# A change to a kernel

A Trainium2 kernel in Tile for eight cores. Each change is traced through the code before it is run; then its result is given, and at the end why.

## The inputs

From the reference program:

~~~python
D_MODEL = 1024
BATCH = 1
SEQ = 2048
DEPTH = 1
PLE_DIM = 256
EXPAND = 2
D_MIX = EXPAND * D_MODEL
GLA_WIDTH = D_MIX // 2
GLA_HEADS = 4
GLA_KEY_WIDTH = GLA_WIDTH // 2
GLA_HEAD_K = GLA_KEY_WIDTH // GLA_HEADS
GLA_HEAD_V = GLA_WIDTH // GLA_HEADS
GLA_GATE_RANK = 16
GLA_GATE_NORMALIZER = 16.0
GLA_CHUNK = 64
SSD_WIDTH = D_MIX - GLA_WIDTH
SSD_HEAD_DIM = 64
SSD_HEADS = SSD_WIDTH // SSD_HEAD_DIM
SSD_GROUPS = 2
SSD_HEADS_PER_GROUP = SSD_HEADS // SSD_GROUPS
SSD_STATE = 128
SSD_CONV = 4
SSD_CHUNK = 64
SSD_CONV_DIM = SSD_WIDTH + 2 * SSD_GROUPS * SSD_STATE
EPS = 1e-6
SPLIT_SIZES = (GLA_KEY_WIDTH, GLA_KEY_WIDTH, GLA_WIDTH, GLA_WIDTH, GLA_GATE_RANK, SSD_WIDTH, SSD_CONV_DIM, SSD_HEADS)
D_IN_PROJ = sum(SPLIT_SIZES)
kernel_name = 'hymba_gla_ssd_hybrid_block'
_first_inputs = setup_float32
_narrow_inputs = setup_float32
~~~

The reference program's inputs, by name, type and shape, before any split over the cores:

~~~text
x: bfloat16 [1, 2048, 1024]
p: bfloat16 [1, 1, 2048, 256]
norm_w: bfloat16 [1, 1024]
w_in: bfloat16 [1, 1024, 5664]
gla_gate_up: bfloat16 [1, 16, 512]
gla_gate_b: bfloat16 [1, 512]
gla_norm_w: bfloat16 [1, 256]
conv_w: bfloat16 [1, 4, 1536]
conv_b: bfloat16 [1, 1536]
dt_bias: bfloat16 [1, 16]
a_log: bfloat16 [1, 16]
d_skip: bfloat16 [1, 16]
ssd_norm_w: bfloat16 [1, 1024]
w_out: bfloat16 [1, 2048, 1024]
w_pe: bfloat16 [1, 256, 1024]
w_pe_gate: bfloat16 [1, 1024, 1024]
pe_norm_w: bfloat16 [1, 1024]
final_norm_w: bfloat16 [1024]
~~~

## The kernel

This version passes the check below. Parts that the changes do not touch are left out, as marked.

~~~python
import numpy as np
import ml_dtypes
import concourse.bass as bass
from concourse import mybir
from concourse.libnrt import PhysicalAddress, get_dma_mask_from_physical, logical_to_physical_core_id
from concourse.kernels.custom_comms.operand import DstId, remote_transfer
BF = mybir.dt.bfloat16
F32 = mybir.dt.float32
AF = mybir.ActivationFunctionType
OP = mybir.AluOpType
AX = ("core_a", "core_b", "hbm")
EPS = 1e-6
ALL = [list(range(8))]
def input_shard_spec():
    return {"x": (None, AX, None), "p": (None, None, AX, None)}
def _consts():
    t = np.arange(128)
    ident = np.eye(128)
    m1 = (t[:, None] > t[None, :]).astype(np.float32)
    m2 = (t[:, None] <= t[None, :]).astype(np.float32)
    lo = (t <= 63).astype(np.float32)
    m2c = m2 - lo[:, None]
    ones = np.ones((128, 128))
    ext = np.stack([np.ones(128), lo], 1)
    return np.concatenate([ident, m1, m2, m2c, ones, ext], 1).astype(ml_dtypes.bfloat16)
def _plan(parity):
    phys = [logical_to_physical_core_id(lg, parity, trn_type="TRN2") for lg in range(128)]
    out = {}
    for lg, ps in enumerate(phys):
# ... lines 30 to 42 left out
        out[ps] = (rank, peers, masks, to_root)
    return out
def kernel(tc, ins, outs):
    nc = tc.nc
    V, S, G, T, SY = nc.vector, nc.scalar, nc.gpsimd, nc.tensor, nc.sync
# ... lines 48 to 51 left out
    with ExitStack() as es:
# ... lines 53 to 57 left out
        ddp = es.enter_context(tc.tile_pool(name="ddp", bufs=1, space=bass.MemoryType.DRAM))
        pj = es.enter_context(tc.psum_pool(name="pj", bufs=4))
        pw = es.enter_context(tc.psum_pool(name="pw", bufs=2))
        def pst(shape, dt=F32):
            return pj.tile(shape, dt, name="ps", tag="pj")
        ident_t = cp.tile([128, 128], BF, name="ident")
        cst = cp.tile([128, 514], BF, name="cst")
# ... lines 65 to 67 left out
        x = cp.tile([128, 2, 1024], BF, name="x")
        win = ins["w_in"][0].rearrange("(k p) n -> p k n", p=128)
        wv = [wp.tile([128, 8, 512], BF, name="wv0", offset=2 * 8192)]
        vec = lambda n: ins[n][0].rearrange("(b p) -> b p", p=128)
        rown = cp.tile([8, 128], BF, name="rown")
# ... lines 73 to 77 left out
        for k in range(0, 8, 2):
            SY.dma_start(out=wv[0][:, k:k + 2], in_=win[:, k:k + 2, 1024:1536])
        nhalf = cp.tile([128, 4], F32, name="nhalf")
        G.memset(nhalf[:], -0.5)
        epsc = cp.tile([128, 4], F32, name="epsc")
        G.memset(epsc[:], EPS)
        wrm = cp.tile([128, 512], BF, name="wrm")
        V.memset(wrm[:], 1.0)
        rowc = cp.tile([60, 128], BF, name="rowc")
        rowm = cp.tile([18, 128], BF, name="rowm")
        gup = cp.tile([17, 512], BF, name="gup")
        warm = cp.tile([128, 4], F32, name="warm")
        dtb = cp.tile([128, 16], BF, name="dtb")
        alg = cp.tile([128, 16], BF, name="alg")
        w_sm = cp.tile([128, 8, 32], BF, name="w_sm")
        def wload(src, name, slot):
            w = wp.tile([128, 8, 512], BF, name=name, offset=slot * 8192)
            SY.dma_start(out=w[:], in_=src)
            return w
        wk = wp.tile([128, 8, 512], BF, name="wk", offset=0)
        def wk_load(hf):
            SY.dma_start(out=wk[:, :, hf * 256:(hf + 1) * 256], in_=win[:, :, 512 + hf * 256:768 + hf * 256])
        wk_load(0)
        SY.dma_start(out=w_sm[:, :, 0:16], in_=win[:, :, 3072:3088])
        SY.dma_start(out=w_sm[:, :, 16:32], in_=win[:, :, 5648:5664])
        SY.dma_start(out=gup[0:16, :], in_=ins["gla_gate_up"][0])
        SY.dma_start(out=gup[16:17, :], in_=ins["gla_gate_b"][0:1, :])
        wk_load(1)
        SY.dma_start(out=cst[:], in_=cst_d[:, 128:642])
        SY.dma_start(out=dtb[:], in_=ins["dt_bias"][0:1, :].partition_broadcast(128))
        SY.dma_start(out=alg[:], in_=ins["a_log"][0:1, :].partition_broadcast(128))
        SY.dma_start(out=rowc[0:48, :], in_=ins["conv_w"][0].rearrange("j (b p) -> (j b) p", p=128))
        SY.dma_start(out=rowc[48:60, :], in_=vec("conv_b"))
        wx = [None] * 3
        def xload(i):
            wx[i] = wload(win[:, :, 4112 + i * 512:4112 + (i + 1) * 512], f"wx{i}", (4, 5, 1)[i])
        xload(0)
        wv.append(wload(win[:, :, 1536:2048], "wv1", 3))
        dsk = cp.tile([128, 16], BF, name="dsk")
        SY.dma_start(out=dsk[:], in_=ins["d_skip"][0:1, :].partition_broadcast(128))
        SY.dma_start(out=rowm[0:8, :], in_=vec("pe_norm_w"))
        SY.dma_start(out=rowm[8:16, :], in_=vec("ssd_norm_w"))
        SY.dma_start(out=rowm[16:18, :], in_=vec("gla_norm_w"))
        swr = cp.tile([128, 1024], BF, name="swr")
        gwr = cp.tile([128, 256], BF, name="gwr")
        fnw = cp.tile([128, 1024], BF, name="fnw")
        uT = cp.tile([128, 8, 260], BF, name="uT")
        pows = {}
        def rstd(ss, n, w, tag):
            rs = tq.tile([128, w], F32, name="rs" + tag, tag=f"rs{w}")
            G.tensor_tensor(ss[0:n, 0:w], ss[0:n, 0:w], epsc[0:n, 0:w], op=OP.add)
            pows[tag] = G.tensor_tensor(rs[0:n, :], ss[0:n, 0:w], nhalf[0:n, 0:w], op=OP.pow)
            return rs
        def sumsq(srcs, n, width, tag):
            ss = tq.tile([128, 4], F32, name="ss" + tag, tag="ss", bufs=4)
            for i, s_ in enumerate(srcs):
                junk = tp.tile([128, 1024], BF, name="junk", tag="jk", bufs=2)
                S.activation(junk[0:n, 0:s_.shape[-1]], s_, AF.Square, scale=width ** -0.5, accum_out=ss[0:n, i:i + 1])
            return ss
        coln = cp.tile([128, 8], F32, name="coln")
        colc = cp.tile([128, 60], F32, name="colc")
        colm = cp.tile([128, 18], F32, name="colm")
        nw, pnw, sw, gw = coln[:], colm[:, 0:8], colm[:, 8:16], colm[:, 16:18]
        def columns(rows, n, *dsts):
            pc = pst([128, 1024], BF)
            T.transpose(pc[:, 0:n], rows[:], ident[0:n, 0:n])
            for d, lo, hi in dsts:
                op = V.tensor_copy(d[:], pc[:, lo:hi])
            return op
        order = tc.manual_schedule(engines={mybir.EngineType.Activation, mybir.EngineType.DVE, mybir.EngineType.Pool,
                                            mybir.EngineType.PE})
        order.__enter__()
        uh = cp.tile([3, 1024], BF, name="uh")
        zero = cp.tile([3, 1024], BF, name="zero")
# ... lines 152 to 154 left out
        gl = cp.tile([17, 256], BF, name="gl")
        G.memset(gl[:], 1.0)
        an = cp.tile([128, 16], F32, name="an")
        S.activation(warm[:], nhalf[:], AF.Softplus)
        wps = pw.tile([128, 1024], F32, name="psw", tag="pw")
        def warm_up(n):
            for _ in range(n):
                T.matmul(wps[:, 0:512], wrm[:, 0:128], wrm[:], start=True, stop=True)
        xTn = wp.tile([128, 8, 256], BF, name="xTn", offset=6 * 8192)
        v = cp.tile([128, 2, 1024], BF, name="v")
        rss, sss = [], []
        junks = [tp.tile([128, 1024], BF, name="junk", tag="jk", bufs=2) for c in range(2)]
        own = lambda k: uT[:, k, 4:260]
        tok = lambda k, c: uT[:, k, 4 + c * 128:132 + c * 128]
        def square(c):
            ss = tq.tile([128, 4], F32, name=f"ssx{c}", tag="ss", bufs=4)
            n = (512, 1024)[c]
            S.activation(junks[c][:, 0:n], x[:, c, 0:n], AF.Square, scale=1.0 / 32, accum_out=ss[:, 0:1])
            if c == 0:
                V.scalar_tensor_tensor(junks[c][:, 512:1024], x[:, c, 512:1024], 1.0 / 1024, x[:, c, 512:1024],
                                       op0=OP.mult, op1=OP.mult, accum_out=ss[:, 1:2])
            sss.append(ss)
        def mean(c):
            ss = sss[c]
            if c == 0:
                V.tensor_scalar(ss[:, 1:2], ss[:, 1:2], ss[:, 0:1], EPS, op0=OP.add, op1=OP.add)
            else:
                V.tensor_scalar(ss[:, 1:2], ss[:, 0:1], EPS, None, op0=OP.add)
            rs = tq.tile([128, 1], F32, name=f"rsx{c}", tag="rs1")
            G.tensor_tensor(rs[:], ss[:, 1:2], nhalf[:, 0:1], op=OP.pow)
            rss.append(rs)
        def x_turn(c):
            pss_ = []
            for lo, hi in ((0, 5), (5, 8)):
                ps = pst([128, hi - lo, 128], BF)
                for k in range(lo, hi):
                    T.transpose(ps[:, k - lo, :], x[:, c, k * 128:(k + 1) * 128], ident)
                pss_.append(ps)
            return pss_
        def x_evac(c, pss_):
            ts = slice(c * 128, c * 128 + 128)
            V.tensor_tensor(xTn[:, 0:5, ts], pss_[0][:], nw[:, 0:5].unsqueeze(2).to_broadcast([128, 5, 128]), op=OP.mult)
            for k in range(5, 8):
                S.activation(xTn[:, k, ts], pss_[1][:, k - 5, :], AF.Copy, scale=nw[:, k:k + 1])
        vps = {}
        def vfirst(c, *ks):
            if c not in vps:
                vps[c] = pst([128, 512])
            for k in ks:
                T.matmul(vps[c][:], xTn[:, k, c * 128:c * 128 + 128], wv[0][:, k, :], start=(k == 0), stop=(k == 7))
            if ks[-1] == 7:
                S.activation(v[:, c, 0:512], vps[c][:], AF.Copy, scale=rss[c][:])
        dgs, rps = {}, {}
        def r_diag(c):
            dg = dgs[c] = tp.tile([128, 2, 128], BF, name=f"dg{c}", tag="gt", bufs=4)
            V.tensor_scalar(dg[:, 0], ident, rss[c][:], None, op0=OP.mult)
            V.scalar_tensor_tensor(dg[:, 1], ident, rss[c][:], dg[:, 0], op0=OP.mult, op1=OP.subtract)
        def r_spread(c):
            rps[c] = pst([128, 128])[:] if c else wps[:, 512:640]
            for i in range(2):
                T.matmul(rps[c], wrm[:, 0:128], dgs[c][:, i], start=(i == 0), stop=(i == 1))
        def u_of(c, lo):
            V.tensor_tensor(uT[:, lo:lo + 4, 4 + c * 128:132 + c * 128], xTn[:, lo:lo + 4, c * 128:c * 128 + 128],
                            rps[c].unsqueeze(1).to_broadcast([128, 4, 128]), op=OP.mult)
# ... lines 219 to 243 left out
        uedge = tp.tile([128, 1024], BF, name="uedge", tag="t2")
# ... lines 245 to 254 left out
        ec.wait_inc(ec.sems[0], 2, acquire=[uh[:]], expected_ns=2500)
        edge.__exit__(None, None, None)
        seg = [wp.tile([128, 2, 16, 64], F32, name=f"seg{c}", offset=(7 + c) * 8192) for c in range(2)]
        for c in range(2):
            G.memset(seg[c][64:128, 0], 0.0)
        cbias = lambda b: colc[:, 48 + b:49 + b]
        kmm = [None] * 8
        def kproj(n):
            for _ in range(n):
                h, k = divmod(len(kmm), 8)
                kmm.append(T.matmul(kps[:, h // 2, h % 2, :], wk[:, k, h * 128:(h + 1) * 128], own(k), start=(k == 0), stop=(k == 7)))
        kps = pw.tile([128, 1024], F32, name="psw", tag="pw")[:].rearrange("p (a h t) -> p a h t", a=2, h=2)
        psm = pw.tile([128, 1024], F32, name="psw", tag="pw")[:, 0:64].rearrange("p (c h) -> p c h", c=2)
# ... lines 268 to 273 left out
        glt = cp.tile([128, 2, 16], BF, name="glt")
        V.tensor_copy(glt[:], psm[:, :, 0:16])
        dv = cp.tile([128, 2, 16], F32, name="dv")
        dt = cp.tile([128, 2, 16], F32, name="dt")
        abf = cp.tile([128, 2, 16], BF, name="abf")
        la = cp.tile([128, 2, 512], BF, name="la")
# ... lines 280 to 293 left out
        V.scalar_tensor_tensor(abf[:], dt[:], -1.0, an[:].unsqueeze(1).to_broadcast([128, 2, 16]),
                               op0=OP.mult, op1=OP.mult)
        order.__exit__(None, None, None)
        early = tc.manual_schedule(engines={mybir.EngineType.PE, mybir.EngineType.SP})
        early.__enter__()
        columns(rowc, 60, (colc, 0, 60))
        kproj(8)
        ee = cp.tile([128, 2, 4, 256], BF, name="ee", tag="ee")
        eq, ek = ee[:, 0], ee[:, 1]
        gx = cp.tile([128, 2, 4, 2], F32, name="gx")
        psx = pst([128, 2, 4, 2])
        for c in range(2):
            for h in range(4):
                T.matmul(psx[:, c, h, :], la[:, c, h * 128:(h + 1) * 128], ext, start=True, stop=True)
        V.tensor_scalar(gx[:], psx[:], -1.0 / 16, None, op0=OP.mult)
        psc = pw.tile([128, 1024], F32, name="psw", tag="pw")
        for c in range(2):
# ... lines 311 to 315 left out
        g_lm = cp.tile([128, 2, 4], F32, name="g_lm")
        g_el = cp.tile([128, 2, 4], F32, name="g_el")
        g_em = cp.tile([128, 2, 4], F32, name="g_em")
        g_c1 = cp.tile([128, 4], F32, name="g_c1")
        V.tensor_tensor(g_lm[:], gx[:, :, :, 0], gx[:, :, :, 1], op=OP.subtract)
        S.activation(g_lm[:], g_lm[:], AF.Exp)
        S.activation(g_el[:], gx[:, :, :, 0], AF.Exp)
        S.activation(g_em[:], gx[:, :, :, 1], AF.Exp)
        V.tensor_tensor(g_c1[:], g_el[:, 0, :], g_em[:, 1, :], op=OP.mult)
        kproj(8)
        ps = pst([128, 8, 4], BF)
        for k in range(8):
            T.transpose(ps[:, k, 0:3], uh[0:3, k * 128:(k + 1) * 128], ident[0:3, 0:3])
        V.tensor_tensor(uT[:, :, 1:4], ps[:, :, 0:3], nw.unsqueeze(2).to_broadcast([128, 8, 3]), op=OP.mult)
        pct = pst([128, 256])
        for c in range(2):
            T.matmul(pct[0:16, c * 128:(c + 1) * 128], abf[:, c, :], m2, start=True, stop=True)
        xload(2)
        cumt = cp.tile([16, 256], F32, name="cumt")
        V.tensor_copy(cumt[:], pct[0:16, :])
        cum_d = ddp.tile([2, 2, 1024], F32, name="cum_d")
        SY.dma_start(out=cum_d[:].rearrange("c f (h i) -> h c f i", h=16), in_=cumt[:].rearrange("h (c f i) -> h c f i", c=2, f=2))
        def seg_load(c):
            SY.dma_start(out=seg[c][0:64].rearrange("p f h i -> p (f h i)"),
                         in_=cum_d[c:c + 1].rearrange("c f n -> c (f n)").partition_broadcast(64))
            SY.dma_start(out=seg[c][64:128, 1].rearrange("p h i -> p (h i)"), in_=cum_d[c, 1:2, :].partition_broadcast(64))
        xload(1)
        seg_load(0)
        pid = SY.partition_id()
        psd = pst([128, 112])
        T.matmul(psd[:, 96:112], ones, abf[:, 0, :], start=True, stop=False)
        T.matmul(psd[:, 96:112], ones, abf[:, 1, :], start=False, stop=True)
        T.matmul(psd[:, 0:16], m1, abf[:, 0, :], start=True, stop=True)
        T.matmul(psd[:, 16:32], ones, abf[:, 1, :], start=True, stop=True)
        T.matmul(psd[:, 32:48], m1, abf[:, 1, :], start=True, stop=True)
        T.matmul(psd[:, 48:64], m2, abf[:, 0, :], start=True, stop=True)
        T.matmul(psd[:, 64:80], m2, abf[:, 1, :], start=True, stop=True)
        T.matmul(psd[:, 80:96], ones, abf[:, 0, :], start=True, stop=True)
        wd = cp.tile([128, 7, 16], F32, name="wd")
        wd_exp = S.activation(wd[:], psd[:].rearrange("p (a h) -> p a h", a=7), AF.Exp)
        tc.add_manual_dep(S.activation(warm[:, 1:2], nhalf[:, 0:1], AF.Silu).ins, wd_exp.ins.name, mybir.DependencyInfo(
            mybir.DependencyClass.Sync, mybir.DependencyReason.DATA), reason="order")
        ncj = cp.tile([128, 2, 16], F32, name="ncj")
        V.tensor_scalar(ncj[:], psd[:, 48:80].rearrange("p (c h) -> p c h", c=2), -1.0, None, op0=OP.mult)
        ecum = lambda c: wd[:, 3 + c, :]
        ecl = wd[:, 5, :]
        V.tensor_tensor(wd[:, 0, :], wd[:, 0, :], dt[:, 0, :], op=OP.mult)
        V.tensor_tensor(wd[:, 2, :], wd[:, 2, :], dt[:, 1, :], op=OP.mult)
        kd = cp.tile([128, 4, 256], BF, name="kd")
        for hp in range(2):
            V.tensor_tensor(kd[:, hp * 2:hp * 2 + 2, :], kps[:, hp], ek[:, hp * 2:hp * 2 + 2, :], op=OP.mult)
        W = cp.tile([128, 2, 2, 8, 128], BF, name="W", tag="W")
        def after(op, *others):
            for other in others:
                tc.add_manual_dep(op.ins, other.ins.name, mybir.DependencyInfo(
                    mybir.DependencyClass.Sync, mybir.DependencyReason.DATA), reason="order")
            return op
        def seg_diff(c, g):
            part = seg[c][:, :, g * 8:g * 8 + 8, :]
            G.tensor_tensor(part, part, ncj[:, c, g * 8:g * 8 + 8].unsqueeze(1).unsqueeze(3).to_broadcast([128, 2, 8, 64]), op=OP.add)
        def seg_min(c, g):
            part = seg[c][:, :, g * 8:g * 8 + 8, :]
            return V.tensor_scalar(part, part, 0.0, None, op0=OP.min)
        def seg_exp(c, g):
            return S.activation(W[:, c, g].rearrange("p h (f i) -> p f h i", f=2), seg[c][:, :, g * 8:g * 8 + 8, :], AF.Exp)
        xb = cp.tile([128, 12, 256], BF, name="xb", tag="Q")
        def xbc(b):
            ps = pst([128, 512])
            for k in range(8):
                T.matmul(ps[:, 0:259], wx[b // 4][:, k, (b % 4) * 128:(b % 4 + 1) * 128], uT[:, k, 1:260],
                         start=(k == 0), stop=(k == 7))
            acc = dp.tile([128, 256], F32, name="acc", tag="acc")
            first = S.activation(acc[:], ps[:, 0:256], AF.Identity, scale=colc[:, b:b + 1], bias=cbias(b))
            for j in range(1, 4):
                op = V.scalar_tensor_tensor(xb[:, b, :] if j == 3 else acc[:], ps[:, j:256 + j],
                                            colc[:, j * 12 + b:j * 12 + b + 1], acc[:], op0=OP.mult, op1=OP.add)
            return first, op
        ksc = cp.tile([128, 2, 4, 128], BF, name="ksc", tag="S")
        kt = cp.tile([128, 2, 4, 128], BF, name="kt")
        def ktok(i):
            c = i
            G.tensor_tensor(ksc[:, i], kd[:, :, c * 128:(c + 1) * 128], g_lm[:, c, :].unsqueeze(2).to_broadcast([128, 4, 128]),
                            op=OP.mult)
            SY.dma_start_transpose(out=kt[:, i], in_=ksc[:, i].rearrange("p h t -> p (h t)"))
        def vproj(c, q):
            ps, fs = pst([128, 512]), slice(512 + q * 256, 768 + q * 256)
            for k in range(8):
                T.matmul(ps[:, 0:256], tok(k, c), wv[1][:, k, q * 256:q * 256 + 256], start=(k == 0), stop=(k == 7))
            return S.copy(v[:, c, fs], ps[:, 0:256])
        xs = cp.tile([128, 8, 2, 128], BF, name="xs")
        btok = cp.tile([128, 2, 2, 128], BF, name="btok")
        bct = cp.tile([128, 4, 256], BF, name="bct")
        cbm = cp.tile([128, 2, 2, 128], BF, name="cbm")
        cb_last = []
        def cb_mm():
            cb = pst([128, 512])
            ps = cb[:].rearrange("p (c g i) -> p c g i", c=2, g=2)
            for c in range(2):
                for g in range(2):
                    cb_last[:] = [T.matmul(ps[:, c, g, :], bct[:, g, c * 128:(c + 1) * 128],
                                           bct[:, 2 + g, c * 128:(c + 1) * 128], start=True, stop=True)]
            return cb
        def cb_scores(cb):
            op = V.tensor_tensor(cbm[:].rearrange("p c g i -> p (c g) i"), cb[:].rearrange("p (a i) -> p a i", a=4),
                            m2.unsqueeze(1).to_broadcast([128, 4, 128]), op=OP.mult)
            return op
        def w_mult(c):
            for g in range(2):
                last = V.tensor_tensor(W[:, c, g], W[:, c, g], cbm[:, c, g, :].unsqueeze(1).to_broadcast([128, 8, 128]),
                                       op=OP.mult)
            return last
        def xs_tok(hf):
            SY.dma_start_transpose(out=xs[:, hf * 4:hf * 4 + 4].rearrange("p b c q -> p (b c) q"),
                                   in_=xb[:, hf * 4:hf * 4 + 4, :].rearrange("p b t -> p (b t)"))
        for g in range(2):
            seg_diff(0, g)
        for b in range(3):
            xbc(b)
        vproj(0, 0)
        ktok(0)
        ktok(1)
        xbc(3)
        xq, _ = xbc(8)
        after(S.activation(xb[:, 0:4, :], xb[:, 0:4, :], AF.Silu), xq)
        xs_tok(0)
        seg_load(1)
        wq = wp.tile([128, 8, 512], BF, name="wq", offset=6 * 8192)
        SY.dma_start(out=wq[:, :, 0:256], in_=win[:, :, 0:256])
        xbc(9)
        vproj(0, 1)
        xbc(4)
        xbc(5)
        xq, _ = xbc(6)
        after(S.activation(bct[:, 0:2], xb[:, 8:10, :], AF.Silu), xq)
        SY.dma_start_transpose(out=btok[:].rearrange("p g c n -> p (g c) n"), in_=bct[:, 0:2, :].rearrange("p g t -> p (g t)"))
        SY.dma_start(out=wq[:, :, 256:512], in_=win[:, :, 256:512])
        wg = [wp.tile([128, 8, 512], BF, name="wg0", offset=0)]
        SY.dma_start(out=wg[0][:, 0:2], in_=win[:, 0:2, 2048:2560])
        xbc(7)
        vproj(1, 0)
        xq, _ = xbc(10)
        after(S.activation(xb[:, 4:8, :], xb[:, 4:8, :], AF.Silu), xq)
        vproj(1, 1)
        acc, conv = xbc(11)
        early.__exit__(None, None, None)
        early = tc.manual_schedule(engines={mybir.EngineType.PE, mybir.EngineType.SP, mybir.EngineType.DVE,
                                            mybir.EngineType.Activation})
        early.__enter__()
        xs_tok(1)
        SY.dma_start(out=wg[0][:, 2:8], in_=win[:, 2:8, 2048:2560])
        wg.append(wload(win[:, :, 2560:3072], "wg1", 1))
        SY.dma_start(out=gwr[:], in_=ins["gla_norm_w"][0:1, :].partition_broadcast(128))
        wz = [wp.tile([128, 8, 512], BF, name=f"wz{i}", offset=(4 + i) * 8192) for i in range(2)]
        after(columns(rowm, 18, (colm, 0, 18)), conv)
        st32 = cp.tile([128, 8, 131], F32, name="st", tag="S")
        st, dec = st32[:].bitcast(BF), st32[:, :, 128:131]
        g_dec = cp.tile([128, 4], F32, name="g_dec")
        V.tensor_tensor(g_dec[:], g_el[:, 0, :], g_el[:, 1, :], op=OP.mult)
        for i in range(2):
            V.tensor_copy(dec[:, i::2, 0], g_dec[:])
        V.tensor_copy(dec[:, :, 1:3], wd[:, 6, :].rearrange("p (r s) -> p r s", s=2))
        xr = lambda c: xs[:, :, c, :].rearrange("p b (s q) -> p b s q", s=2)
        pair = lambda a: a.rearrange("p (b s q) -> p b s q", s=2, q=64)
        perh = lambda a: a.rearrange("p (b s) -> p b s", s=2).unsqueeze(3).to_broadcast([128, a.shape[-1] // 2, 2, 64])
        bc16 = lambda a: a.unsqueeze(2).to_broadcast([128, 16, 64])
        sdec = wp.tile([128, 1024], F32, name="sdec", offset=2 * 8192)
        xe = cp.tile([128, 3, 1024], BF, name="xe", tag="R")
        def xe_of(e, i, hf):
            hs = slice(hf * 8, hf * 8 + 8)
            return e.tensor_tensor(pair(xe[:, i, hf * 512:(hf + 1) * 512]), xr(i // 2)[:, hf * 4:hf * 4 + 4], perh(wd[:, i, hs]),
                                   op=OP.mult)
        xe_of(G, 0, 0)
        xe_of(G, 2, 0)
        for g in range(2):
            seg_diff(1, g)
        seg_min(0, 0)
        hv = lambda a: a.rearrange("p (r q) -> p r q", r=2)
        s0m = cp.tile([128, 4, 256], BF, name="s0m")
        s0s = cp.tile([128, 1024], BF, name="s0s")
        pss = {}
        def ssd_state(c, g):
            gs = slice(g * 512, (g + 1) * 512)
            ps = pss[c, g] = p1[:, c * 512:c * 512 + 512] if g else pst([128, 512])[:]
            T.matmul(ps, btok[:, g, c, :], xe[:, 2 * c, gs], start=True, stop=True)
        def state_dec(e, g):
            gs, hs = slice(g * 512, (g + 1) * 512), slice(g * 8, g * 8 + 8)
            op = e.tensor_tensor(sdec[:, gs].rearrange("p (h q) -> p h q", h=8), pss[0, g].rearrange("p (h q) -> p h q", h=8),
                                 wd[:, 1, hs].unsqueeze(2).to_broadcast([128, 8, 64]), op=OP.mult)
            return op
        def state_sum(g):
            return V.tensor_tensor(st[:, g * 4:g * 4 + 4, 128:256], pss[1, g].rearrange("p (r q) -> p r q", r=4),
                            sdec[:, g * 512:(g + 1) * 512].rearrange("p (r q) -> p r q", r=4), op=OP.add)
        p0, p1 = (pw.tile([128, 1024], F32, name="psw", tag="pw") for _ in range(2))
        loc = cp.tile([128, 1024], F32, name="loc")
        qps = []
        qmm = []
        def qproj(n):
            for _ in range(n):
                h, k = divmod(len(qmm), 8)
                if k == 0 and h % 2 == 0:
                    qps.append(pst([128, 2, 256]))
                qmm.append(T.matmul(qps[-1][:, h % 2, :], wq[:, k, h * 128:(h + 1) * 128], own(k), start=(k == 0), stop=(k == 7)))
        for h in range(4):
            hs = slice(h * 256, (h + 1) * 256)
            if h == 2:
                qproj(4)
# ... lines 522 to 525 left out
        ssd_state(1, 0)
        locs = [S.copy(loc[:, ls], p1[:, ls]) for ls in (slice(0, 512), slice(512, 1024))]
        after(locs[0], acc)
        def st_gla(h):
            hs = slice(h * 256, (h + 1) * 256)
            return V.scalar_tensor_tensor(st[:, 2 * h:2 * h + 2, 0:128], hv(p0[:, hs]), g_el[:, 1, h:h + 1], hv(loc[:, hs]),
                                          op0=OP.mult, op1=OP.add)
        for h in range(4):
            s0m_ = S.activation(s0m[:, h, :], p0[:, h * 256:(h + 1) * 256], AF.Copy, scale=g_em[:, 1, h:h + 1])
        xe_of(G, 0, 1)
        xe_of(G, 2, 1)
        for h in range(4):
            op = st_gla(h)
        after(SY.dma_start(out=wz[0][:, 0:4], in_=win[:, 0:4, 3088:3600]), op)
        S.copy(s0s[:, 0:512], pss[0, 0])
        S.activation(bct[:, 2:4], xb[:, 10:12, :], AF.Silu)
        state_dec(V, 0)
        state_sum(0)
        seg_min(0, 1)
        qproj(18)
        ssd_state(0, 1)
        ssd_state(1, 1)
        s0s1 = S.copy(s0s[:, 512:1024], pss[0, 1])
        cbs = cb_mm()
        state_dec(V, 1)
        last = state_sum(1)
        early.__exit__(None, None, None)
        late = tc.manual_schedule(engines={mybir.EngineType.PE, mybir.EngineType.DVE, mybir.EngineType.SP, mybir.EngineType.Pool})
        late.__enter__()
        for g in range(2):
            behind = after(seg_min(1, g), last)
        cb_scores(cbs)
        qd = cp.tile([128, 4, 256], BF, name="qd")
        wo_d = ins["w_out"][0].rearrange("(a k p) n -> a p k n", a=2, p=128)
        wo0 = wp.tile([128, 8, 512], BF, name="wo00", offset=7 * 8192)
        after(SY.dma_start(out=wz[0][:, 4:8], in_=win[:, 4:8, 3088:3600]), behind)
        SY.dma_start(out=wz[1][:], in_=win[:, :, 3600:4112])
        SY.dma_start(out=swr[:], in_=ins["ssd_norm_w"][0:1, :].partition_broadcast(128))
        wo = [[wo0], []]
        def qdec(hp):
            V.scalar_tensor_tensor(qd[:, hp * 2:hp * 2 + 2, :], qps[hp][:], 128.0 ** -0.5, eq[:, hp * 2:hp * 2 + 2, :],
                                   op0=OP.mult, op1=OP.mult)
        qdec(0)
        qdec(1)
        segs = [after(seg_exp(c, g), s0m_, s0s1) for c in range(2) for g in range(2)]
        rc32 = cp.tile([128, 8, 131], F32, name="rc", tag="Q")
        rc = rc32[:].bitcast(BF)
        pre = cp.tile([128, 8, 256], BF, name="pre", tag="P")
        pin_s = cp.tile([128, 8, 256], BF, name="pin_s")
        G.memset(pre[:, 0, :], 0.0)
        sc = cp.tile([128, 2, 4, 128], BF, name="sc")
        G.memset(sc[64:128, :, :, 0:64], 0.0)
        xch = tc.collective(replica_groups=ALL, shared_outs=[rc32[:], pin_s[:]], sems=2)
        xc = xch.__enter__()
        def alltoall(sem, dst, src):
            for arm in tc.SwitchCoreId([mybir.EngineType.Pool], n=256):
                rank, peers, masks, _ = plans[arm.node_id_4 & 1][arm.pa.phys]
                moves = []
                for r in range(8):
                    to = PhysicalAddress.from_phys(peers[r])
                    moves.append(remote_transfer(
                        dst_ids=[DstId(rid=to.rid, pnc=to.pnc)], dma_engine_mask=masks[r],
                        remote_sem=sem.sem, src=src[:, r, :], dst=dst[:, rank, :]))
                xc.remote_dma_fused(moves)
            xc.wait_inc(sem, 16, acquire=[dst[:]], expected_ns=2500)
        alltoall(xc.sems[0], rc32, st32)
        sz = cp.tile([128, 2, 1024], BF, name="sz")
        sg = cp.tile([128, 2, 1024], BF, name="sg")
        def zg(c, a, hf):
            dst, ws = ((sg, wg), (sz, wz))[a]
            fs = slice(hf * 512, (hf + 1) * 512)
            ps = pst([128, 512])
            for k in range(8):
                T.matmul(ps[:], tok(k, c), ws[hf][:, k, :], start=(k == 0), stop=(k == 7))
            S.activation(dst[:, c, fs], ps[:], AF.Silu)
        def zg_wide(c, a, prev=None):
            dst, ws = ((sg, wg), (sz, wz))[a]
            ps = pw.tile([128, 1024], F32, name="psw", tag="pw")
            for hf in range(2):
                for k in range(8):
                    mm = T.matmul(ps[:, hf * 512:(hf + 1) * 512], tok(k, c), ws[hf][:, k, :], start=(k == 0), stop=(k == 7))
                    if prev and hf == k == 0:
                        after(mm, prev)
            return S.activation(dst[:, c, :], ps[:], AF.Silu)
        def gate_norm(c):
            sgc = sg[:, c, :].rearrange("p (h q) -> p h q", h=4)
            G.tensor_tensor(sgc, sgc, gwr[:].unsqueeze(1).to_broadcast([128, 4, 256]), op=OP.mult)
        xdt = cp.tile([128, 2, 1024], BF, name="xdt")
        def xdt_of(c):
            return G.tensor_tensor(pair(xdt[:, c, :]), xr(c), perh(dt[:, c, :]), op=OP.mult)
        def xsd_of(c):
            G.tensor_tensor(xr(c), xr(c), perh(dsk[:]), op=OP.mult)
        after(xdt_of(0), behind)
        xsd_of(0)
        after(zg_wide(0, 0, qmm[-1]), *segs)
        gate_norm(0)
        rdec = rc32[:, :, 128:131]
        V.tensor_copy(pre[:, 1, :], rc[:, 0, 0:256])
        for m in range(2, 8):
            for lo, hi, d in ((0, 128, 0), (128, 192, 1), (192, 256, 2)):
                last = V.scalar_tensor_tensor(pre[:, m, lo:hi], pre[:, m - 1, lo:hi], rdec[:, m - 1, d:d + 1],
                                              rc[:, m - 1, lo:hi], op0=OP.mult, op1=OP.add)
        alltoall(xc.sems[1], pin_s, pre)
        xch.__exit__(None, None, None)
        wpg_d = ins["w_pe_gate"][0].rearrange("(k p) n -> p k n", p=128)
        wo1 = wp.tile([128, 8, 512], BF, name="wo01", offset=2 * 8192)
        wo2 = wp.tile([128, 8, 512], BF, name="wo11", offset=3 * 8192)
        wo3 = wp.tile([128, 8, 512], BF, name="wo10", offset=8 * 8192)
        wpg = [wp.tile([128, 8, 512], BF, name="wpg0", offset=6 * 8192), None]
        wpe = cp.tile([128, 2, 1024], BF, name="wpe", tag="ee")
        def late_load(w, src, ks=slice(None)):
            load = SY.dma_start(out=w[:, ks], in_=src[:, ks])
            tc.add_manual_dep(load.ins, last.ins.name, mybir.DependencyInfo(
                mybir.DependencyClass.Sync, mybir.DependencyReason.DATA), reason="weights behind the exchange")
        late_load(wo0, wo_d[0][:, :, 0:512])
        wo[0].append(wo3)
        wo[1] = [wo1, wo2]
        w_mult(0)
        def scores(c):
            ps = pst([128, 4, 128])
            for h in range(4):
                T.matmul(ps[:, h, :], kd[:, h, c * 128:(c + 1) * 128], qd[:, h, c * 128:(c + 1) * 128],
                         start=True, stop=True)
            V.tensor_tensor(sc[:, c, :, 64:128], ps[:, :, 64:128],
                            m2[:, 64:128].unsqueeze(1).to_broadcast([128, 4, 64]), op=OP.mult)
            V.tensor_tensor(sc[0:64, c, :, 0:64], ps[0:64, :, 0:64],
                            m2[0:64, 0:64].unsqueeze(1).to_broadcast([64, 4, 64]), op=OP.mult)
        xdt_of(1)
        zg_wide(1, 0)
        gate_norm(1)
        scores(0)
        scores(1)
        zg_wide(0, 1)
        sig = cp.tile([128, 2, 1024], BF, name="sig", tag="P")
        sis1 = cp.tile([128, 1024], BF, name="sis1")
        for h in range(4):
            sig_ = V.tensor_scalar(hv(sig[:, 0, h * 256:(h + 1) * 256]), pin_s[:, 2 * h:2 * h + 2, 0:128], g_em[:, 0, h:h + 1],
                            None, op0=OP.mult)
        w_mult(1)
        pT = cp.tile([128, 2, 256], BF, name="pT")
        after(SY.dma_start_transpose(out=pT[:], in_=ins["p"][0, 0]), sig_)
        late_load(wpe, ins["w_pe"][0].rearrange("(k p) n -> p k n", p=128))
        late_load(wo1, wo_d[0][:, :, 512:1024], slice(0, 4))
        for h in range(4):
            hs = slice(h * 256, (h + 1) * 256)
            V.scalar_tensor_tensor(hv(sig[:, 1, hs]), pin_s[:, 2 * h:2 * h + 2, 0:128], g_c1[:, h:h + 1],
                                   hv(s0m[:, h, :]), op0=OP.mult, op1=OP.add)
        late.__exit__(None, None, None)
        late = tc.manual_schedule(engines={mybir.EngineType.PE, mybir.EngineType.SP, mybir.EngineType.Pool})
        late.__enter__()
        pe = cp.tile([128, 2, 1024], BF, name="pe", tag="R")
        mx = cp.tile([128, 16, 256], BF, name="mx", tag="Q")
        ogs, yns, pys, pos = [None, None], [None, None], [None, None], [None, None]
        def gla_out(c):
            cs = slice(c * 128, (c + 1) * 128)
            po = pw.tile([128, 1024], F32, name="psw", tag="pw")
            for h in range(4):
                hs = slice(h * 256, (h + 1) * 256)
                T.matmul(po[:, hs], sc[:, c, h, :], v[:, c, hs], start=True, stop=False)
                T.matmul(po[:, hs], qd[:, h, cs], sig[:, c, hs], start=False, stop=True)
            pos[c] = po, rstd(sumsq([po[:, h * 256:(h + 1) * 256] for h in range(4)], 128, 256, f"o{c}"), 128, 4, f"o{c}")
        def gla_fin(c):
            po, rs = pos[c]
            og = ogs[c] = tp.tile([128, 1024], BF, name="og", tag="t2")
            for h in range(4):
                hs = slice(h * 256, (h + 1) * 256)
                V.scalar_tensor_tensor(og[:, hs], po[:, hs], rs[:, h:h + 1], sg[:, c, hs], op0=OP.mult, op1=OP.mult)
        def ssd_in(c):
            py = pys[c] = pw.tile([128, 1024], F32, name="psw", tag="pw")
            for h in range(16):
                T.matmul(py[:, h * 64:(h + 1) * 64], W[:, c, h // 8, h % 8, :], xdt[:, c, h * 64:(h + 1) * 64],
                         start=True, stop=True)
        def ssd_out(c):
            cs = slice(c * 128, (c + 1) * 128)
            yn = yns[c] = tp.tile([128, 1024], BF, name="yn", tag="t2")
            for g in range(2):
                gs = slice(g * 512, (g + 1) * 512)
                pi = pst([128, 512])
                T.matmul(pi[:], bct[:, 2 + g, cs], sis1[:, gs] if c else pin_s[:, g * 4:g * 4 + 4, 128:256],
                         start=True, stop=True)
                V.tensor_tensor(yn[:, gs].rearrange("p (h q) -> p h q", h=8), pi[:].rearrange("p (h q) -> p h q", h=8),
                                ecum(c)[:, g * 8:(g + 1) * 8].unsqueeze(2).to_broadcast([128, 8, 64]), op=OP.mult)
                yb = yn[:, gs].rearrange("p (b q) -> p b q", q=128)
                V.tensor_tensor(yb, yb, xs[:, g * 4:g * 4 + 4, c, :], op=OP.add)
        def ssd_fin(c):
            py, yn = pys[c], yns[c]
            for g in range(2):
                gs = slice(g * 512, (g + 1) * 512)
                op = V.tensor_tensor(yn[:, gs], py[:, gs], yn[:, gs], op=OP.add)
                if g:
                    after(op, prev)
                prev = V.tensor_tensor(yn[:, gs], yn[:, gs], sz[:, c, gs], op=OP.mult)
            rs = rstd(sumsq([yn[:, g * 512:(g + 1) * 512] for g in range(2)], 128, 512, f"y{c}"), 128, 2, f"y{c}")
            for g in range(2):
                gs = slice(g * 512, (g + 1) * 512)
                V.scalar_tensor_tensor(yn[:, gs], yn[:, gs], rs[:, g:g + 1], swr[:, gs], op0=OP.mult, op1=OP.mult)
        def mixT(a, c):
            cs = slice(c * 128, (c + 1) * 128)
            src = (ogs, yns)[a][c]
            SY.dma_start_transpose(out=mx[:, a * 8:a * 8 + 8, cs], in_=src[:])
        def pe_proj(c):
            for hf in range(2):
                ps = pst([128, 512])
                for k in range(2):
                    T.matmul(ps[:], pT[:, k, c * 128:(c + 1) * 128], wpe[:, k, hf * 512:(hf + 1) * 512],
                             start=(k == 0), stop=(k == 1))
                S.activation(pe[:, c, hf * 512:(hf + 1) * 512], ps[:], AF.Copy, scale=0.5)
        hbs = [tp.tile([128, 1024], BF, name=f"hb{c}", tag="t2") for c in range(2)]
        hTs = [tp.tile([128, 8, 128], BF, name=f"hT{c}", tag="t2") for c in range(2)]
        rhs_, hss, hjk = [None, None], [None, None], [None, None]
        ops = {}
        def oproj(c, hf, a):
            cs, fs = slice(c * 128, (c + 1) * 128), slice(hf * 512, (hf + 1) * 512)
            if a == 0:
                ops[c, hf] = pst([128, 512])
            ps = ops[c, hf]
            for k in range(8):
                T.matmul(ps[:], mx[:, a * 8 + k, cs], wo[hf][a][:, k, :], start=(a == 0 and k == 0),
                         stop=(a == 1 and k == 7))
            if a:
                V.tensor_tensor(hbs[c][:, fs], ps[:], x[:, c, fs], op=OP.add)
        def hT_of(c, hf):
            hb, hT = hbs[c], hTs[c]
            if not hf:
                hss[c] = tq.tile([128, 4], F32, name=f"ssh{c}", tag="ss", bufs=4)
                hjk[c] = tp.tile([128, 1024], BF, name="junk", tag="jk", bufs=2)
# ... lines 752 to 757 left out
            if hf:
                ss = hss[c]
                S.activation(hjk[c][:, 512:1024], hb[:, 512:1024], AF.Square, scale=1.0 / 32, accum_out=ss[:, 1:2])
                rs = tq.tile([128, 1], F32, name=f"rsh{c}", tag="rs1")
                V.tensor_scalar(ss[:, 1:2], ss[:, 1:2], ss[:, 0:1], EPS, op0=OP.add, op1=OP.add)
                G.tensor_tensor(rs[:], ss[:, 1:2], nhalf[:, 0:1], op=OP.pow)
                rhs_[c] = tq.tile([128, 1], F32, name="rh", tag="rh")
                V.tensor_scalar(rhs_[c][:], rs[:], 0.5, None, op0=OP.mult)
                V.tensor_tensor(hb[:], hb[:], pe[:, c, :], op=OP.add)
        fin = [wp.tile([128, 8, 1024], BF, name=f"fin{c}", offset=(0, 4)[c] * 8192) for c in range(2)]
# ... lines 768 to 790 left out
        fss = [tq.tile([128, 8], F32, name=f"fss{c}", tag="fss") for c in range(2)]
        mines = [tp.tile([128, 1024], BF, name=f"mine{c}", tag="t2") for c in range(2)]
        def gates(c, parts):
            hb, hT, rh, mine, fss_ = hbs[c], hTs[c], rhs_[c], mines[c], fss[c]
            gts = []
            junk = tp.tile([128, 1024], BF, name="junk", tag="jk", bufs=2)
            def square(i):
                lo, hi = parts[i]
                S.activation(junk[:, lo:hi], hb[:, lo:hi], AF.Square, scale=1.0 / 32, accum_out=fss_[:, i:i + 1])
            for i, (lo, hi) in enumerate(parts):
                if i == 3:
                    yield
                n, fs = hi - lo, slice(lo, hi)
                if i == 0:
                    ps_ = [pst([128, 512]), pst([128, 512])]
# ... lines 806 to 813 left out
                gt = tp.tile([128, 512], BF, name="gt", tag="gt", bufs=4)
# ... lines 815 to 822 left out
            V.tensor_scalar(fss_[:, 4:5], fss_[:, 0:1], fss_[:, 1:2], EPS, op0=OP.add, op1=OP.add)
            V.scalar_tensor_tensor(junk[:, lo:hi], hb[:, lo:hi], 1.0 / 1024, hb[:, lo:hi], op0=OP.mult, op1=OP.mult,
                                   accum_out=fss_[:, 3:4])
            V.tensor_scalar(fss_[:, 5:6], fss_[:, 3:4], fss_[:, 2:3], fss_[:, 4:5], op0=OP.add, op1=OP.add)
            rs = tq.tile([128, 1], F32, name=f"rsf{c}", tag="rs1")
            G.tensor_tensor(rs[:], fss_[:, 5:6], nhalf[:, 0:1], op=OP.pow)
            for lo, hi in parts[2:]:
                V.tensor_tensor(mine[:, lo:hi], hb[:, lo:hi], fnw[:, lo:hi], op=OP.mult)
            for q in range(4):
                qs = slice(q * 256, q * 256 + 256)
                V.tensor_scalar(mine[:, qs], mine[:, qs], rs[:], None, op0=OP.mult)
            send(c, mine)
        gla_out(0)
        G.tensor_tensor(sis1[:].rearrange("p (h q) -> p h q", h=16),
                        pin_s[:, :, 128:256].rearrange("p r (s q) -> p r s q", s=2),
                        ecl.rearrange("p (r s) -> p r s", s=2).unsqueeze(3).to_broadcast([128, 8, 2, 64]), op=OP.mult)
        G.tensor_tensor(sis1[:], sis1[:], s0s[:], op=OP.add)
        ssd_out(0)
        ssd_in(0)
        gla_fin(0)
        mixT(0, 0)
        late_load(wo1, wo_d[0][:, :, 512:1024], slice(4, 8))
        late_load(wo3, wo_d[1][:, :, 0:512])
        ssd_fin(0)
        xsd_of(1)
        mixT(1, 0)
        late_load(wo2, wo_d[1][:, :, 512:1024], slice(0, 4))
        late_load(wo2, wo_d[1][:, :, 512:1024], slice(4, 8))
        zg(1, 1, 0)
        zg(1, 1, 1)
        gla_out(1)
        ssd_in(1)
        pe_proj(0)
        oproj(0, 0, 0)
        ssd_out(1)
        gla_fin(1)
        mixT(0, 1)
        late_load(wpg[0], wpg_d[:, :, 0:512])
        wpg[1] = cp.tile([128, 8, 512], BF, name="wpg1", tag="W")
        SY.dma_start(out=wpg[1][:], in_=wpg_d[:, :, 512:1024])
        ssd_fin(1)
        mixT(1, 1)
        SY.dma_start(out=fnw[:], in_=ins["final_norm_w"].rearrange("(a n) -> a n", a=1).partition_broadcast(128))
        oproj(0, 1, 0)
        oproj(0, 0, 1)
        oproj(0, 1, 1)
        hT_of(0, 0)
        oproj(1, 0, 0)
        hT_of(0, 1)
        oproj(1, 1, 0)
        late.__exit__(None, None, None)
        gather = tc.collective(replica_groups=ALL, shared_outs=[fin[0][:], fin[1][:]], sems=10)
        cc = gather.__enter__()
# ... lines 876 to 883 left out
        hT_of(1, 1)
        late.__exit__(None, None, None)
        last_ = tc.manual_schedule(engines={mybir.EngineType.PE, mybir.EngineType.Activation, mybir.EngineType.DVE})
        last_.__enter__()
        list(gates(1, [(0, 256), (256, 512), (512, 896), (896, 1024)]))
        last_.__exit__(None, None, None)
        gather.__exit__(None, None, None)
~~~

## The check

Each version is built for the chip and then run in the instruction-level simulator with its race detector on. The run must end, and the outputs must be finite and agree with the reference within bounds. A version can fail by a data race, a semaphore race, a deadlock, NaN or inf, wrong values, a read of memory that it has not written, or a refusal by the build. The simulator fills memory that was never written with NaN and refuses most reads of bytes that still belong to an earlier tile. Tile gives a tile its slot at its first write; tiles of one tag take their slots in the order in which the code first writes them, while other ready work may be reordered; a deadlock over slots is found when the kernel is built.

## Change 1, to the kernel above

~~~diff
--- before.py
+++ after.py
@@ -340,7 +340,6 @@
                          in_=cum_d[c:c + 1].rearrange("c f n -> c (f n)").partition_broadcast(64))
             SY.dma_start(out=seg[c][64:128, 1].rearrange("p h i -> p (h i)"), in_=cum_d[c, 1:2, :].partition_broadcast(64))
         xload(1)
-        seg_load(0)
         pid = SY.partition_id()
         psd = pst([128, 112])
         T.matmul(psd[:, 96:112], ones, abf[:, 0, :], start=True, stop=False)
@@ -373,9 +372,9 @@
         def seg_diff(c, g):
             part = seg[c][:, :, g * 8:g * 8 + 8, :]
             G.tensor_tensor(part, part, ncj[:, c, g * 8:g * 8 + 8].unsqueeze(1).unsqueeze(3).to_broadcast([128, 2, 8, 64]), op=OP.add)
-        def seg_min(c, g):
+        def seg_min(c, g, e=V):
             part = seg[c][:, :, g * 8:g * 8 + 8, :]
-            return V.tensor_scalar(part, part, 0.0, None, op0=OP.min)
+            return e.tensor_scalar(part, part, 0.0, None, op0=OP.min)
         def seg_exp(c, g):
             return S.activation(W[:, c, g].rearrange("p h (f i) -> p f h i", f=2), seg[c][:, :, g * 8:g * 8 + 8, :], AF.Exp)
         xb = cp.tile([128, 12, 256], BF, name="xb", tag="Q")
@@ -434,6 +433,7 @@
         vproj(0, 0)
         ktok(0)
         ktok(1)
+        seg_load(0)
         xbc(3)
         xq, _ = xbc(8)
         after(S.activation(xb[:, 0:4, :], xb[:, 0:4, :], AF.Silu), xq)
@@ -450,7 +450,7 @@
         SY.dma_start_transpose(out=btok[:].rearrange("p g c n -> p (g c) n"), in_=bct[:, 0:2, :].rearrange("p g t -> p (g t)"))
         SY.dma_start(out=wq[:, :, 256:512], in_=win[:, :, 256:512])
         wg = [wp.tile([128, 8, 512], BF, name="wg0", offset=0)]
-        SY.dma_start(out=wg[0][:, 0:2], in_=win[:, 0:2, 2048:2560])
+        SY.dma_start(out=wg[0][:, 0:3], in_=win[:, 0:3, 2048:2560])
         xbc(7)
         vproj(1, 0)
         xq, _ = xbc(10)
@@ -462,7 +462,7 @@
                                             mybir.EngineType.Activation})
         early.__enter__()
         xs_tok(1)
-        SY.dma_start(out=wg[0][:, 2:8], in_=win[:, 2:8, 2048:2560])
+        SY.dma_start(out=wg[0][:, 3:8], in_=win[:, 3:8, 2048:2560])
         wg.append(wload(win[:, :, 2560:3072], "wg1", 1))
         SY.dma_start(out=gwr[:], in_=ins["gla_norm_w"][0:1, :].partition_broadcast(128))
         wz = [wp.tile([128, 8, 512], BF, name=f"wz{i}", offset=(4 + i) * 8192) for i in range(2)]
@@ -553,8 +553,8 @@
         late = tc.manual_schedule(engines={mybir.EngineType.PE, mybir.EngineType.DVE, mybir.EngineType.SP, mybir.EngineType.Pool})
         late.__enter__()
         for g in range(2):
-            behind = after(seg_min(1, g), last)
-        cb_scores(cbs)
+            seg_min(1, g, G)
+        behind = after(cb_scores(cbs), last)
         qd = cp.tile([128, 4, 256], BF, name="qd")
         wo_d = ins["w_out"][0].rearrange("(a k p) n -> a p k n", a=2, p=128)
         wo0 = wp.tile([128, 8, 512], BF, name="wo00", offset=7 * 8192)
@@ -568,6 +568,7 @@
         qdec(0)
         qdec(1)
         segs = [after(seg_exp(c, g), s0m_, s0s1) for c in range(2) for g in range(2)]
+        w_mult(0)
         rc32 = cp.tile([128, 8, 131], F32, name="rc", tag="Q")
         rc = rc32[:].bitcast(BF)
         pre = cp.tile([128, 8, 256], BF, name="pre", tag="P")
@@ -640,7 +641,6 @@
         late_load(wo0, wo_d[0][:, :, 0:512])
         wo[0].append(wo3)
         wo[1] = [wo1, wo2]
-        w_mult(0)
         def scores(c):
             ps = pst([128, 4, 128])
             for h in range(4):
@@ -655,13 +655,13 @@
         gate_norm(1)
         scores(0)
         scores(1)
+        w_mult(1)
         zg_wide(0, 1)
         sig = cp.tile([128, 2, 1024], BF, name="sig", tag="P")
         sis1 = cp.tile([128, 1024], BF, name="sis1")
         for h in range(4):
             sig_ = V.tensor_scalar(hv(sig[:, 0, h * 256:(h + 1) * 256]), pin_s[:, 2 * h:2 * h + 2, 0:128], g_em[:, 0, h:h + 1],
                             None, op0=OP.mult)
-        w_mult(1)
         pT = cp.tile([128, 2, 256], BF, name="pT")
         after(SY.dma_start_transpose(out=pT[:], in_=ins["p"][0, 0]), sig_)
         late_load(wpe, ins["w_pe"][0].rearrange("(k p) n -> p k n", p=128))
@@ -842,10 +842,11 @@
         gla_fin(0)
         mixT(0, 0)
         late_load(wo1, wo_d[0][:, :, 512:1024], slice(4, 8))
-        late_load(wo3, wo_d[1][:, :, 0:512])
+        late_load(wo3, wo_d[1][:, :, 0:512], slice(0, 4))
         ssd_fin(0)
         xsd_of(1)
         mixT(1, 0)
+        late_load(wo3, wo_d[1][:, :, 0:512], slice(4, 8))
         late_load(wo2, wo_d[1][:, :, 512:1024], slice(0, 4))
         late_load(wo2, wo_d[1][:, :, 512:1024], slice(4, 8))
         zg(1, 1, 0)
~~~

### Trace

1. The diff, hunk by hunk.
 - `seg_load(0)` is removed after `xload(1)`. It holds two DMAs from `cum_d` into `seg[0]`.
 - `seg_min` gains an engine argument `e=V`.
 - `seg_load(0)` is re-inserted after `ktok(1)`.
 - The `wg[0]` load split moves from 0:2 and 2:8 to 0:3 and 3:8 (two hunks).
 - `seg_min(1, g)` moves to Pool, and `behind` becomes the `cb_scores` operation tied after `last`.
 - `w_mult(0)` moves up, to just after `segs`.
 - The old `w_mult(0)` goes.
 - `w_mult(1)` moves up, ahead of `zg_wide(0, 1)`.
 - The `wo3` load is cut into k 0:4 and 4:8, with the second half after `mixT(1, 0)`.

2. The first and third hunks together: who writes `seg[0]`, and when? The tile is `wp.tile([128, 2, 16, 64], F32, name=f"seg{c}", offset=(7 + c) * 8192)`, 2*16*64*4 = 8192 bytes per partition, so `seg[0]` fills bytes 57344 to 65535 of the pool `wp` in each partition. Its printed writers, in-place updates apart, are:
 - `G.memset(seg[c][64:128, 0], 0.0)`, covering partitions 64 to 127, f = 0 only, bytes 0 to 4095 of the tile.
 - `seg_load(0)`, first DMA: partitions 0 to 63, both f halves.
 - `seg_load(0)`, second DMA: partitions 64 to 127, f = 1.
 So before `seg_load(0)`, partitions 0 to 63 are entirely unwritten, and partitions 64 to 127 are unwritten in f = 1.

3. Readers of `seg[0]` in code order after the change. `seg_diff(0, g)` is called here, in lines the diff does not touch:
 `for g in range(2): seg_diff(0, g)`, then `for b in range(3): xbc(b)`, `vproj(0, 0)`, `ktok(0)`, `ktok(1)`, and only then the new `seg_load(0)`.
 The hunk at `vproj(0, 0)` adds the load below `ktok(1)`; no hunk moves the `seg_diff(0, g)` loop. Before the change the load stood after `xload(1)`, above that loop, so the order was load then add. Now it is add then load.

4. Could another line have filled the missing parts before the loop? The helper `seg_load` is defined just above the removed call. From there to the loop no lines are left out, and the printed statements write `psd`, `wd`, `warm`, `ncj`, `kd`; `W`, `xb`, `ksc` and the others are only declared. `xload(1)` writes `wx1` at slot 1, and `xload(2)` at slot 5. Nothing there writes slot 7. Lines left out earlier could not use the values of `cum_d`, because `cum_d` is created after them.

5. Run the loop by hand. First trip, g = 0: `part = seg[0][:, :, 0:8, :]`, 128 partitions by 2 by 8 by 64. `G.tensor_tensor(part, part, ncj[...], op=OP.add)` reads 1024 fp32 per partition. For partition 0 all 1024 are unwritten; for partition 100 the first 512 are the memset zeros and the other 512 are unwritten. Last trip, g = 1: heads 8 to 15, the same picture. Both trips read the unwritten region.

6. Could the scheduler place the DMA before the add anyway? Pool is not among the engines of this `early` block (`PE`, `SP`), so its work may be reordered where ready. But dependencies are recorded as the code is traced: the add is recorded as accessing `part` first, and the later DMA writes the same bytes, so the DMA must wait for the add. Reordering against that edge is not open. The add's own inputs are `ncj` and the memset bytes, so it becomes ready as soon as `ncj` lands, and it runs on memory nobody wrote. On every schedule the read comes before the write.

7. Downstream effect, for completeness. `seg_load(0)` then overwrites the whole region except the zeroed block with the raw `cum_d` values, so the subtraction of the running sums is lost for chunk 0: `seg_min(0, g)` would take min(cum, 0) rather than min(cum_i - cum_j, 0), and `seg_exp(0, g)` would feed wrong decay factors into `W[:, 0]`. In the block the DMA leaves alone (partitions 64 to 127, f = 0) the sum stays 0 + ncj. So even with harmless contents in the unwritten bytes the values would be wrong, though this is met later than the read.

8. Does the SP wait chain make a cycle? `seg_load(0)` waits on the Pool adds, which wait on `ncj`, which needs `psd` from PE. In SP order it follows the `ktok` transposes, which need `ksc` on Pool, which needs `kd` and `g_lm`. None of these needs a later SP item, so no cycle appears.

9. `seg_min(1, g, G)`: the operand is fp32 in SBUF, so the Trainium skill's ban on Pool touching PSUM does not apply. The bytes were written by `seg_diff(1, g)`, also on Pool and with the same partitions per core; Tile supplies the waits, and `seg_exp(1, g)` on ACT reads after. Legal and ordered.

10. `behind = after(cb_scores(cbs), last)`: `cb_scores` returns `op`, a DVE instruction that reads `cb` in PSUM and `m2`. `last` is `state_sum(1)`, earlier on DVE. The later `after(..., behind)` calls on the SP load and on `xdt_of(0)` remain valid, since `behind` is now earlier than both.

11. `w_mult(0)` reads `cbm`, written by `cb_scores` above it, and `W[:, 0]`, written by `seg_exp(0, g)` just above in code. DVE waits on ACT there; the exps wait on `s0m_`, `s0s1` and the minima, all issued earlier. `w_mult(1)` likewise needs `seg_exp(1, g)`, which has Pool minima placed before the exchange's Pool work. No cycle follows from these.

12. Weight splits. `wg[0]` gets k 0:3 and 3:8, all eight. `wo3` gets 0:4 and 4:8 through `late_load`, whose `ks` argument exists; its first consumer is `oproj(0, 0, 1)`, well after both. `wo3` sits in slot 8 over `seg[1]`, last read by `seg_exp(1, g)`, earlier in code. These hold.

13. Weighing up: one certain fault remains, from steps 3 to 6. The Pool add in `seg_diff(0, 0)` should be the first to meet it, reading `seg[0]` where only the memset block has been written. The wrong decay of step 7 comes after it, and NaN would only be the visible form of the same read. The forecast is a refused read of never-written memory.

Verdict before the run: it reads memory that it has not written, or goes out of bounds (chance of passing: 3 in 100).

### Result

The version read memory that it had not written, or went out of bounds.

~~~text
concourse.bass_interp.WorkerFailure: Worker process crashed during simulation: 1 (exit code 1), 4 (exit code 1), 5 (exit code 1), 6 (exit code 1), 7 (exit code 1), 8 (exit code 1)
Worker 1 raised RuntimeError: Attempt to read data for sbuf tensor seg0_531 (id: 47) accessed memory that's partially uninitialized
(The other workers' errors are in this exception's `raised`, and on stderr.)
~~~

## Trying a fix

Step 6 found this fault: the message's `seg0_531` is `seg[0]`, partly uninitialized because only `G.memset(seg[c][64:128, 0], 0.0)` precedes the `seg_diff(0, g)` reads. The re-inserted `seg_load(0)` set it off. Moving the adds below it keeps the intended later load; `seg_load(1)` already precedes its adds.

~~~diff
--- before.py
+++ after.py
@@ -427,6 +427,4 @@
             SY.dma_start_transpose(out=xs[:, hf * 4:hf * 4 + 4].rearrange("p b c q -> p (b c) q"),
                                    in_=xb[:, hf * 4:hf * 4 + 4, :].rearrange("p b t -> p (b t)"))
-        for g in range(2):
-            seg_diff(0, g)
         for b in range(3):
             xbc(b)
@@ -435,4 +433,6 @@
         ktok(1)
         seg_load(0)
+        for g in range(2):
+            seg_diff(0, g)
         xbc(3)
         xq, _ = xbc(8)
~~~

The two loads and the memset now fill all of `seg[0]` before both adds, so the read is defined and the minima and exponentials get differences again. The load's SP place needs only the `ktok` products, and no producer of those needs the adds, so no cycle appears. Slot 7 gains no new tenant. A second fault among the moved `w_mult` calls, the Pool minima or the split loads could have been hidden, but steps 8 to 12 speak against one. Chance of passing: 88 in 100.

The patched version passed the check.

The pass confirms that every byte of `seg[0]` which the adds read now has a writer before them. It does not test the Pool minima, the moved `w_mult` calls or the load splits each alone, and the patched version was not run on a chip. The patch cures the fault and adds no order beyond what the adds need. It gives up the adds' place ahead of the first convolutions; the later load stays.

## Why change 1 failed

The rule comes from the code and the run: every byte of a tile that an operation like this Pool add reads, in place or not, needs a writer traced before it, since Tile orders accesses as they are traced. Before the change, `seg_load(0)` stood above the loop and protected it.

A chip would be harmed too (not run): the later load overwrites the sum, so `ncj` is lost wherever it writes, and `seg_exp(0, g)` gets wrong decay inputs.

The trace in hindsight. The forecast before the change was run was right, and steps 3 to 6 decided it.

Step 4 is false in one detail: "`xload(1)` writes `wx1` at slot 1, and `xload(2)` at slot 5". The tuple `(4, 5, 1)[i]` gives slot 5 for `xload(1)` and slot 1 for `xload(2)`. Slot 7 is untouched either way, so the finding stands.

Recounted: 8192 bytes at offset 57344, a memset block of 4096 bytes, and 1024 elements per partition and trip all hold.

The lost `ncj` of step 7 has the same cause, and the patched version does not have it. Its run leaves the Pool `seg_min`, the new `behind`, the moved `w_mult` calls and the load splits without a simulator fault.

To carry over. When a load is moved later in the traced code, list every reader of its tile, in-place updates included, and check that each one that needs the loaded bytes still stands below the load. A partial memset of the tile does not cover the rest.
